# Feed-forward grouping changed to 4, 9 and 9, with the half-sequence operand preparation re-spread and two retention outputs moved to the mix pool

A Trainium2 kernel in Tile, reviewed for correctness before it was run.

## The reference

~~~python
import math
import jax, jax.numpy as jnp
from jax import lax
import numpy as np
D_MODEL = 1024
BATCH = 1
SEQ = 512
DEPTH = 2
DA_HEADS = 4
DA_QK_DIM = 64
DA_V_DIM = 2 * DA_QK_DIM
RET_HEADS = 4
RET_QK_DIM = 64
RET_V_DIM = 64
RET_CHUNK = 128
SC_WIDTH = 256
SC_GROUPS = 4
CONV_W = 3
D_FF = 2816
REL_BUCKETS = 32
REL_MAX_DIST = 128
ROPE_THETA = 10000.0
Q_BLOCK = 128
EPS = 1e-6
N_BRANCH = 3
DA_QK_W = DA_HEADS * 2 * DA_QK_DIM
DA_V_W = DA_HEADS * DA_V_DIM
RET_QK_W = RET_HEADS * RET_QK_DIM
RET_V_W = RET_HEADS * RET_V_DIM
IN_SPLITS = (DA_QK_W, DA_QK_W, DA_V_W,
             RET_QK_W, RET_QK_W, RET_V_W, RET_V_W,
             SC_WIDTH, SC_WIDTH, SC_WIDTH,
             N_BRANCH * D_MODEL)
IN_WIDTH = 2 * DA_QK_W + DA_V_W + 2 * RET_QK_W + 2 * RET_V_W + 3 * SC_WIDTH + N_BRANCH * D_MODEL
kernel_name = "hybrid_gated_diffattn_retention_shortconv"
def rmsnorm(x, g):
    xf = x.astype(jnp.float32)
    y = xf * lax.rsqrt(jnp.mean(xf * xf, axis=-1, keepdims=True) + EPS)
    return (y * g.astype(jnp.float32)).astype(x.dtype)
def causal_dwconv(x, w, b):
    S = x.shape[1]
    K = w.shape[0]
    xp = jnp.pad(x, ((0, 0), (K - 1, 0), (0, 0)))
    y = b + xp[:, 0:S] * w[0]
    for k in range(1, K):
        y = y + xp[:, k:k + S] * w[k]
    return y
def rel_bucket(n):
    max_exact = REL_BUCKETS // 2
    nf = jnp.maximum(n, 1).astype(jnp.float32)
    large = max_exact + (jnp.log(nf / max_exact) / math.log(REL_MAX_DIST / max_exact)
                         * (REL_BUCKETS - max_exact)).astype(jnp.int32)
    large = jnp.minimum(large, REL_BUCKETS - 1)
    return jnp.where(n < max_exact, n, large)
def rotary(x, pos):
    d = x.shape[-1]
    half = d // 2
    inv = ROPE_THETA ** (-jnp.arange(half, dtype=jnp.float32) / half)
    ang = pos.astype(jnp.float32)[:, None] * inv[None, :]
    cos = jnp.cos(ang)[None, :, None, :]
    sin = jnp.sin(ang)[None, :, None, :]
    xf = x.astype(jnp.float32)
    x1, x2 = xf[..., :half], xf[..., half:]
    return jnp.concatenate([x1 * cos - x2 * sin, x2 * cos + x1 * sin], axis=-1)
def diff_attention(q, k, v, lam, bias_dist):
    B, S, H = q.shape[0], q.shape[1], q.shape[2]
    qh = jnp.transpose(q, (0, 2, 3, 1, 4)).astype(jnp.float32)
    kh = jnp.transpose(k, (0, 2, 3, 1, 4)).astype(jnp.float32)
    vh = jnp.transpose(v, (0, 2, 1, 3)).astype(jnp.float32)
    kpos = jnp.arange(S)
    neg = jnp.finfo(jnp.float32).min
    def block(i):
        start = i * Q_BLOCK
        qb = lax.dynamic_slice_in_dim(qh, start, Q_BLOCK, axis=3)
        dist = (start + jnp.arange(Q_BLOCK))[:, None] - kpos[None, :]
        bias = jnp.transpose(bias_dist[jnp.maximum(dist, 0)], (2, 0, 1)).astype(jnp.float32)
        s = jnp.einsum('bhmqd,bhmkd->bhmqk', qb, kh) + bias[None, :, None]
        s = jnp.where(dist >= 0, s, neg)
        p = jax.nn.softmax(s, axis=-1)
        a = p[:, :, 0] - lam * p[:, :, 1]
        return jnp.einsum('bhqk,bhke->bhqe', a, vh)
    out = lax.map(block, jnp.arange(S // Q_BLOCK))
    return jnp.transpose(out, (1, 0, 3, 2, 4)).reshape(B, S, H, -1)
def retention(q, k, v):
    B, S, H, dk = q.shape
    dv = v.shape[-1]
    C = RET_CHUNK
    N = S // C
    lg = jnp.log(1.0 - 2.0 ** (-5.0 - jnp.arange(H, dtype=jnp.float32)))
    to_chunks = lambda t: jnp.transpose(t.astype(jnp.float32).reshape(B, N, C, H, t.shape[-1]), (0, 3, 1, 2, 4))
    qc, kc, vc = to_chunks(q), to_chunks(k), to_chunks(v)
    idx = jnp.arange(C, dtype=jnp.float32)
    diff = idx[:, None] - idx[None, :]
    d_intra = jnp.where(diff[None] >= 0, jnp.exp(lg[:, None, None] * jnp.maximum(diff, 0.0)[None]), 0.0)
    inner = jnp.einsum('bhncd,bhnjd->bhncj', qc, kc) * d_intra[None, :, None]
    inner = jnp.einsum('bhncj,bhnje->bhnce', inner, vc)
    k_dec = kc * jnp.exp(lg[:, None] * (C - 1 - idx)[None])[None, :, None, :, None]
    kv = jnp.einsum('bhncd,bhnce->nbhde', k_dec, vc)
    chunk_decay = jnp.exp(lg * C)[None, :, None, None]
    def step(R, kv_n):
        return R * chunk_decay + kv_n, R
    _, R_prev = lax.scan(step, jnp.zeros((B, H, dk, dv), jnp.float32), kv)
    q_dec = qc * jnp.exp(lg[:, None] * (idx + 1.0)[None])[None, :, None, :, None]
    cross = jnp.einsum('bhncd,nbhde->bhnce', q_dec, R_prev)
    o = inner + cross
    return jnp.transpose(o, (0, 2, 3, 1, 4)).reshape(B, S, H, dv)
def setup_inputs(seed: int = 0) -> dict:
    key = jax.random.key(seed)
    ks = jax.random.split(key, 24)
    f32 = jnp.float32
    nrm = lambda k, shape, s: jax.random.normal(k, shape, f32) * s
    gain = lambda k, shape: 1.0 + 0.05 * jax.random.normal(k, shape, f32)
    return {
        "x": nrm(ks[0], (BATCH, SEQ, D_MODEL), 1.0),
        "rel_bias": nrm(ks[1], (REL_BUCKETS, DA_HEADS), 0.5),
        "norm_mix_g": gain(ks[2], (DEPTH, D_MODEL)),
        "w_in": nrm(ks[3], (DEPTH, D_MODEL, IN_WIDTH), D_MODEL ** -0.5),
        "b_gate": nrm(ks[4], (DEPTH, N_BRANCH * D_MODEL), 0.02),
        "da_q_norm_g": gain(ks[5], (DEPTH, DA_QK_DIM)),
        "da_k_norm_g": gain(ks[6], (DEPTH, DA_QK_DIM)),
        "da_lambda": nrm(ks[7], (DEPTH, 4, DA_QK_DIM), 0.1),
        "da_subln_g": gain(ks[8], (DEPTH, DA_V_DIM)),
        "ret_norm_g": gain(ks[9], (DEPTH, RET_V_DIM)),
        "sc_conv_w": nrm(ks[10], (DEPTH, CONV_W, SC_WIDTH), CONV_W ** -0.5),
        "sc_conv_b": nrm(ks[11], (DEPTH, SC_WIDTH), 0.02),
        "w_branch_da": nrm(ks[12], (DEPTH, DA_V_W, D_MODEL), DA_V_W ** -0.5),
        "w_branch_ret": nrm(ks[13], (DEPTH, RET_V_W, D_MODEL), RET_V_W ** -0.5),
        "w_branch_sc": nrm(ks[14], (DEPTH, SC_WIDTH, D_MODEL), SC_WIDTH ** -0.5),
        "w_out": nrm(ks[15], (DEPTH, D_MODEL, D_MODEL), 0.5 * D_MODEL ** -0.5),
        "norm_ffn_g": gain(ks[16], (DEPTH, D_MODEL)),
        "w_ffn_in": nrm(ks[17], (DEPTH, D_MODEL, 2 * D_FF), D_MODEL ** -0.5),
        "ffn_conv_w": nrm(ks[18], (DEPTH, CONV_W, D_FF), CONV_W ** -0.5),
        "ffn_conv_b": nrm(ks[19], (DEPTH, D_FF), 0.02),
        "w_ffn_out": nrm(ks[20], (DEPTH, D_FF, D_MODEL), 0.5 * D_FF ** -0.5),
    }
def reference(x, rel_bias, norm_mix_g, w_in, b_gate, da_q_norm_g, da_k_norm_g, da_lambda,
              da_subln_g, ret_norm_g, sc_conv_w, sc_conv_b, w_branch_da, w_branch_ret,
              w_branch_sc, w_out, norm_ffn_g, w_ffn_in, ffn_conv_w, ffn_conv_b, w_ffn_out):
    B, S, D = x.shape
    pos = jnp.arange(S)
    bias_dist = rel_bias[rel_bucket(pos)]
    offs = np.cumsum(IN_SPLITS)[:-1].tolist()
    for l in range(DEPTH):
        h = rmsnorm(x, norm_mix_g[l])
        proj = jnp.einsum('bsd,de->bse', h, w_in[l])
        (da_q, da_k, da_v, r_q, r_k, r_v, r_g,
         sc_b, sc_c, sc_x, gate_pre) = jnp.split(proj, offs, axis=-1)
        lam_init = 0.8 - 0.6 * math.exp(-0.3 * l)
        lp = da_lambda[l].astype(jnp.float32)
        lam = jnp.exp(jnp.sum(lp[0] * lp[1])) - jnp.exp(jnp.sum(lp[2] * lp[3])) + lam_init
        q = rmsnorm(da_q.reshape(B, S, DA_HEADS, 2, DA_QK_DIM), da_q_norm_g[l]) * (DA_QK_DIM ** -0.5)
        k = rmsnorm(da_k.reshape(B, S, DA_HEADS, 2, DA_QK_DIM), da_k_norm_g[l])
        v = da_v.reshape(B, S, DA_HEADS, DA_V_DIM)
        o_da = diff_attention(q, k, v, lam, bias_dist)
        o_da = (rmsnorm(o_da, da_subln_g[l]) * (1.0 - lam_init)).astype(x.dtype).reshape(B, S, DA_V_W)
        rq = rotary(r_q.reshape(B, S, RET_HEADS, RET_QK_DIM), pos)
        rk = rotary(r_k.reshape(B, S, RET_HEADS, RET_QK_DIM), pos) * (RET_QK_DIM ** -0.5)
        rv = r_v.reshape(B, S, RET_HEADS, RET_V_DIM)
        o_ret = rmsnorm(retention(rq, rk, rv), ret_norm_g[l]).reshape(B, S, RET_V_W)
        o_ret = (o_ret * jax.nn.silu(r_g.astype(jnp.float32))).astype(x.dtype)
        o_sc = sc_b * causal_dwconv(sc_c * sc_x, sc_conv_w[l], sc_conv_b[l])
        gates = jax.nn.sigmoid((gate_pre + b_gate[l]).astype(jnp.float32)).astype(x.dtype)
        gates = gates.reshape(B, S, N_BRANCH, D)
        y = (gates[:, :, 0] * jnp.einsum('bse,ed->bsd', o_da, w_branch_da[l])
             + gates[:, :, 1] * jnp.einsum('bse,ed->bsd', o_ret, w_branch_ret[l])
             + gates[:, :, 2] * jnp.einsum('bse,ed->bsd', o_sc, w_branch_sc[l]))
        x = x + jnp.einsum('bsd,de->bse', y, w_out[l])
        h = rmsnorm(x, norm_ffn_g[l])
        gu = jnp.einsum('bsd,df->bsf', h, w_ffn_in[l])
        g_ff, u_ff = gu[..., :D_FF], gu[..., D_FF:]
        g_ff = causal_dwconv(g_ff, ffn_conv_w[l], ffn_conv_b[l])
        x = x + jnp.einsum('bsf,fd->bsd', jax.nn.silu(g_ff) * u_ff, w_ffn_out[l])
    return x
_drawn_inputs = setup_inputs
def setup_inputs(seed=0):
    import zlib
    import numpy as np
    out = dict(_drawn_inputs(seed))
    spreads = {}
    factors = {'b_gate': 8.0,
     'da_q_norm_g': 3.538,
     'da_k_norm_g': 3.935,
     'da_subln_g': 3.94,
     'ret_norm_g': 4.405,
     'sc_conv_b': 7.136,
     'ffn_conv_b': 7.273}
    for name, (base, spread) in spreads.items():
        noise = np.random.default_rng([zlib.crc32(name.encode()), seed]).standard_normal(out[name].shape)
        drawn = base * np.exp(spread * noise) if base else spread * noise
        out[name] = __import__('jax').numpy.asarray(drawn.astype(out[name].dtype))
    for name, factor in factors.items():
        out[name] = (out[name] * factor).astype(out[name].dtype)
    return out
~~~

## The kernel before

This version passed the check below.

~~~python
import math
from contextlib import ExitStack
import numpy as np
import concourse.bass as bass
import concourse.tile as tile
from concourse import mybir
from concourse.masks import make_identity
from concourse._compat import with_exitstack
F32 = mybir.dt.float32
F32R = mybir.dt.float32r
I32 = mybir.dt.int32
AF = mybir.ActivationFunctionType
ALU = mybir.AluOpType
AX = mybir.AxisListType
PSUM = bass.MemoryType.PSUM
DRAM = bass.MemoryType.DRAM
P = 128
D = 1024
S = 512
DEPTH = 2
KT = D // P
ST = S // P
H = 4
DFF = 2816
FT = DFF // P
GROUPS = (5, 9, 8)
HALF = S // 2
BUCKETS = 32
MAX_DIST = 128
EPS = 1e-6
BIG = 1.0e30
NTU = 30
STATS = 2
WARM = 11
SINGLE = 1
FILL = 80
SOME = 5
COVER = 3.9
DONE = object()
HL = 3
NN = 9
G_MIX, G_FFN, B_GATE, G_Q, G_K, G_SUB, G_RET = 0, 8, 16, 40, 41, 42, 43
SC_W, SC_B, FF_W, FF_B, NPAR = 44, 50, 52, 118, 140
@with_exitstack
def trunk(ctx, tc, xT, wr, wh, wt, wda, wret, wsc, wo, wf, w2, par, lamp, relb, onehot, mask, rope, gtab, out):
    nc = tc.nc
    V, A, G, T = nc.vector, nc.scalar, nc.gpsimd, nc.tensor
    cp = ctx.enter_context(tc.tile_pool(name="cp", bufs=1))
    wp = ctx.enter_context(tc.tile_pool(name="wp", bufs=3))
    tp = ctx.enter_context(tc.tile_pool(name="tp", bufs=1))
    sp = ctx.enter_context(tc.tile_pool(name="sp", bufs=4))
    ctx.enter_context(tc.tile_pool(name="edge", bufs=1, side="right")).tile([P, 8], F32, name="edge")
    phase = [None]
    pm = ctx.enter_context(tc.tile_pool(name="pm", bufs=4, space=PSUM))
    pa = ctx.enter_context(tc.tile_pool(name="pa", bufs=4, space=PSUM))
    dr = ctx.enter_context(tc.tile_pool(name="dr", bufs=1, space=DRAM))
    def temp(name, w=S):
        return tp.tile([P, w], F32, tag="s", name=name, bufs=6, padded_shape=[P, S])
    def gslot(name):
        return phase[0].tile([P, S], F32, tag="g", name=name, bufs=9)
    def pairN(name):
        return tp.tile([P, 2, S], F32R, tag="N", name=name, bufs=NN)
    def pairA(name, w=S):
        return phase[0].tile([P, 2, w], F32R, tag="aT", name=name, bufs=2, padded_shape=[P, 2, S])
    def slotX(name):
        return tp.tile([P, 2, S], F32R, tag="x", name=name, bufs=KT)
    def wide(name, dt=F32R):
        return tp.tile([P, ST, 256], dt, tag="N", name=name, bufs=NN)
    def run(steps):
        for _ in steps:
            pass
    def weave(first, second):
        due = 0.0
        for _ in first:
            due += COVER
            while due > 0.0:
                cost = next(second, None)
                if cost is None:
                    break
                due -= cost
        run(second)
    def staggered(tasks):
        t = 0
        while tasks:
            live = []
            for start, task in tasks:
                if start <= t and next(task, DONE) is DONE:
                    continue
                live.append((start, task))
            tasks = live
            t += 1
            yield
    def small(n, name):
        return sp.tile([P, n], F32, tag=f"s{n}", name=name, bufs=8)
    def main(name):
        return pm.tile([P, S], F32, tag="main", name=name)
    def aux(name):
        return pa.tile([P, S], F32, tag="aux", name=name)
    starting = [True]
    def ordered(i):
        if starting[0]:
            tc.keep_in_program_order(i)
        return i
    def load_w(src, name):
        n = src.shape[1]
        with tc.high_priority():
            raw = wp.tile([P, n], F32, tag="raw", bufs=2, name="raw_" + name, padded_shape=[P, 2 * D])
            ordered(nc.sync.dma_start(raw, src))
        return raw
    def split_w(raw, name):
        n = int(np.prod(raw.shape[1:]))
        with tc.high_priority():
            tag, bufs = ("", HL) if 2 * n > D else ("b", 2)
            hi, lo = [
                wp.tile([P, n], F32R, tag=t + tag, name=f"{t}_{name}", padded_shape=[P, D if n > D // 2 else D // 2], bufs=bufs)
                for t in ("hi", "lo")
            ]
            flat = len(raw.shape) == 2
            h, w = [t if flat else t.rearrange("p (b n) -> p b n", b=raw.shape[1]) for t in (hi, lo)]
            A.copy(h, raw)
            V.tensor_tensor(w, raw, h.bitcast(F32), ALU.subtract)
        return hi, lo
    def weights(src, name):
        return split_w(load_w(src, name), name)
    def mm3(o, a, b, start, stop, more=False):
        T.matmul(o, a[0], b[0], start=start, stop=False, skip_group_check=more)
        T.matmul(o, a[0], b[1], start=False, stop=False, skip_group_check=more)
        T.matmul(o, a[1], b[0], start=False, stop=stop, skip_group_check=more)
    def split(src, hi, lo, g=None):
        if g is None:
            A.copy(hi, src)
            V.tensor_tensor(lo, src, hi.bitcast(F32), ALU.subtract)
        else:
            A.activation(hi, src, AF.Copy, scale=g)
            V.scalar_tensor_tensor(lo, src, g, hi.bitcast(F32), ALU.mult, ALU.subtract)
        return hi, lo
    def split2(src, t, g=None):
        n = src.shape[-1]
        return split(src, t[:, 0, :n], t[:, 1, :n], g)
    ident = cp.tile([P, P], F32, name="ident")
    ones = cp.tile([P, P], F32, name="ones")
    cp.tile([P, FILL], F32, name="fill")
    x = [cp.tile([P, S], F32, name=f"x{k}") for k in range(KT)]
    mask_t = cp.tile([P, P], F32, name="mask_t")
    make_identity(nc, ident)
    G.memset(ones, 1.0)
    warm = cp.tile([P, 32], F32, name="warm")
    A.activation(warm[:, 0:1], ones[:, 0:1], AF.Tanh)
    ps = pa.tile([P, S], F32, tag="aux", name="ps_warm")
    for _ in range(WARM):
        T.matmul(ps[:, :P], ones, ones, start=True, stop=True)
    pars = [cp.tile([P, NPAR], F32, name=f"par{l}") for l in range(DEPTH)]
    with tc.high_priority():
        ordered(nc.sync.dma_start(pars[0], par[0]))
    def load_x(k):
        with tc.high_priority():
            ordered(nc.sync.dma_start(x[k], xT[:, k]))
    gtab_t = cp.tile([P, ST, 8], F32, name="gtab_t")
    def constants():
        for l in range(1, DEPTH):
            nc.sync.dma_start(pars[l], par[l])
        nc.sync.dma_start(gtab_t, gtab)
        nc.sync.dma_start(mask_t, mask)
    skew = dr.tile([H, P * 640], F32, name="skew")
    def biases():
        rb = cp.tile([BUCKETS + 1, 16], F32, name="rb")[:, :H]
        V.memset(rb[BUCKETS : BUCKETS + 1], -BIG)
        G.dma_start(rb[:BUCKETS], relb)
        line = dr.tile([H, 640], F32, name="line")
        for a, b in ((0, 512), (512, 640)):
            oh = temp(f"oh{a}", b - a)[: BUCKETS + 1]
            G.dma_start(oh, onehot[:, a:b])
            ps = aux(f"psb{a}")
            T.matmul(ps[:H, : b - a], rb, oh, start=True, stop=True)
            row = temp(f"line{a}", b - a)[:H]
            V.tensor_copy(row, ps[:H, : b - a])
            G.dma_start(line[:, a:b], row)
        G.dma_start(skew.rearrange("h (p n) -> h p n", n=640), line.unsqueeze(1).broadcast_to([H, P, 640]))
    pads = [cp.tile([P, S + 2], F32, name=f"pad{i}") for i in range(2)]
    for t in pads:
        G.memset(t[:, 0:2], 0.0)
    def rsqrt(f, v, n, name):
        t = sp.tile([P, n], F32, tag=f"nt{n}", name=f"nt{name}", bufs=2)
        V.tensor_scalar(t.bitcast(I32), v.bitcast(I32), 1, None, ALU.logical_shift_right)
        V.tensor_scalar(f.bitcast(I32), t.bitcast(I32), -1.0, float(0x5F3759DF), ALU.mult, ALU.add)
        for _ in range(3):
            V.scalar_tensor_tensor(t, f, -0.5, f, ALU.mult, ALU.mult)
            V.tensor_tensor(t, t, v, ALU.mult)
            V.scalar_tensor_tensor(f, t, 1.5, f, ALU.add, ALU.mult)
    def split_x(l, which, name, k):
        return split2(x[k], slotX(f"xs{k}{name}"), pars[l][:, which + k : which + k + 1])
    def norm_x(name):
        ss = temp(f"ss{name}")
        A.activation(ss, x[0], AF.Square)
        for k in range(1, KT):
            sq = temp(f"sq{k}{name}")
            A.activation(sq, x[k], AF.Square)
            V.tensor_tensor(ss, ss, sq, ALU.add)
        ps = aux(f"pss{name}")
        for st in range(ST):
            T.matmul(ps[:, st : st + 1], ss[:, st * P : (st + 1) * P], ones[:, 0:1], start=True, stop=True)
        ms = small(4, f"ms{name}")
        V.tensor_scalar(ms, ps[:, 0:4], 1.0 / D, EPS, ALU.mult, ALU.add)
        r = sp.tile([P, 4], F32, tag="r", name=f"r{name}", bufs=2)
        rsqrt(r, ms, 4, name)
        pr = transposes(lambda st: r[:, st : st + 1].broadcast_to([P, P]), f"pr{name}")
        rB = sp.tile([P, S], F32, tag="rB", name=f"rB{name}", bufs=1)
        A.copy(rB, pr)
        return r, rB
    def project(xg, ps, w):
        for k, xk in enumerate(xg):
            sl = slice(k * P, (k + 1) * P)
            mm3(ps, (w[0][:, sl], w[1][:, sl]), xk, k == 0, k == len(xg) - 1)
    def rms_cols(sq, n, scale, name):
        ms = small(n, f"ms{name}")
        V.tensor_reduce(ms, sq, AX.X, ALU.add)
        V.tensor_scalar(ms, ms, scale, EPS, ALU.mult, ALU.add)
        f = small(n, f"f{name}")
        rsqrt(f, ms, n, name)
        return f
    def transposes(src, name):
        ps = aux(name)
        for st in range(ST):
            T.transpose(ps[:, st * P : (st + 1) * P], src(st), ident)
        return ps
    def conv(dst, padt, wcol, bcol):
        A.activation(dst, padt[:, 2 : S + 2], AF.Identity, bias=bcol, scale=wcol(2))
        V.scalar_tensor_tensor(dst, padt[:, 1 : S + 1], wcol(1), dst, ALU.mult, ALU.add)
        V.scalar_tensor_tensor(dst, padt[:, 0:S], wcol(0), dst, ALU.mult, ALU.add)
    def layer(l):
        with tc.tile_pool(name=f"mix{l}", bufs=1, reuse_waits="tile", side="right") as mp:
            phase[0] = mp
            mix(l, mp)
        with tc.tile_pool(name=f"ffn{l}", bufs=1, reuse_waits="tile", side="right") as fp:
            ffn(l, fp)
    def mix(l, mp):
        pt = pars[l]
        L = f"L{l}"
        klz = mp.tile([P, 2, S], F32R, name=f"klz{L}")
        state = mp.tile([P, 2, ST - 1, P], F32R, name=f"state{L}")
        qz = [mp.tile([P, ST, 2, P], F32R, name=f"qz{a}{L}") for a in range(2)]
        rope_t = mp.tile([P, 2, ST, 64], F32, name=f"rope{L}")
        bias_t = mp.tile([P, H, S], F32, name=f"bias{L}")
        G.memset(state.bitcast(F32), 0.0)
        G.memset(klz.bitcast(F32), 0.0)
        for t in qz:
            G.memset(t.bitcast(F32), 0.0)
        def tables():
            src = skew[:, 127 : 127 + 639 * P].rearrange("h (p n) -> p h n", n=639)
            G.dma_start(bias_t, src[:, :, :S])
        lam_init = 0.8 - 0.6 * math.exp(-0.3 * l)
        xg = []
        if l:
            xg = [split_x(l, G_MIX, f"m{L}", k) for k in range(KT)]
        def natural(src, w, name, evacuate):
            ps = [main(f"pn{name}{st}")[:, :w] for st in range(ST)]
            for u in range(4):
                for ks in (((2 * u,), (2 * u + 1,)) if u < SINGLE and len(xg) < KT else ((2 * u, 2 * u + 1),)):
                    new = range(len(xg), max(len(xg), KT if ks[-1] == 5 else ks[-1] + 1))
                    for k in new:
                        load_x(k)
                    cols = slice((ks[0] % 2) * w, (ks[-1] % 2 + 1) * w)
                    raw = load_w(src[u, :, cols], f"n{name}{ks[0]}")
                    with tc.high_priority():
                        for k in new:
                            xg.append(split_x(l, G_MIX, f"m{L}", k))
                    hi, lo = split_w(raw, f"n{name}{ks[0]}")
                    if len(xg) == KT:
                        starting[0] = False
                    for st in range(ST):
                        cols = slice(st * P, (st + 1) * P)
                        for j, k in enumerate(ks):
                            sl = slice(j * w, (j + 1) * w)
                            mm3(
                                ps[st],
                                (xg[k][0][:, cols], xg[k][1][:, cols]),
                                (hi[:, sl], lo[:, sl]),
                                k == 0,
                                k == KT - 1,
                            )
                        if ks[-1] == KT - 1:
                            evacuate(st, ps[st])
                yield w / 100.0
        rr = []
        g8 = lambda t: t.rearrange("p (g d) -> p g d", d=64)
        def evacuate_rqk(st, ps):
            pre = temp(f"pre{st}{L}")
            V.tensor_tensor(g8(pre), g8(ps), rret[:, st].unsqueeze(2).broadcast_to([P, 8, 64]), ALU.mult)
            t = gslot(f"rr{st}{L}")
            tb = temp(f"tb{st}{L}")
            cs = rope_t[:, 0, st].unsqueeze(1).broadcast_to([P, 8, 64])
            sn = rope_t[:, 1, st].unsqueeze(1).broadcast_to([P, 8, 64])
            V.tensor_tensor(g8(t), g8(pre), cs, ALU.mult)
            V.tensor_tensor(g8(tb)[:, :, 0:32], g8(pre)[:, :, 32:64], sn[:, :, 0:32], ALU.mult)
            V.tensor_tensor(g8(tb)[:, :, 32:64], g8(pre)[:, :, 0:32], sn[:, :, 32:64], ALU.mult)
            V.tensor_tensor(t, t, tb, ALU.add)
            rr.append(t)
        first = natural(wr[l, 0], S, f"rqk{L}", evacuate_rqk)
        for _ in range(STATS):
            next(first)
        if not l:
            for _ in range(3 - STATS):
                next(first)
            constants()
        nc.sync.dma_start(rope_t, rope)
        r, rB = norm_x(f"m{L}")
        r2 = small(4, f"r2{L}")
        V.tensor_tensor(r2, r, r, ALU.mult)
        V.tensor_scalar(r2, r2, 1.0 / 64, None, ALU.mult)
        rh = small(4, f"rh{L}")
        V.tensor_scalar(rh, r, 0.5, None, ALU.mult)
        rqk = sp.tile([P, ST, 2, 2], F32, tag="rqk", name=f"rqk{L}", bufs=2)
        rb_ = r.unsqueeze(2).broadcast_to([P, ST, 2])
        V.tensor_scalar(rqk[:, :, 0], rb_, -0.125, None, ALU.mult)
        V.tensor_scalar(rqk[:, :, 1], rb_, 1.0, None, ALU.mult)
        rret = sp.tile([P, ST, 8], F32, tag="rret", name=f"rret{L}", bufs=2)
        V.tensor_tensor(rret, gtab_t, r.unsqueeze(2).broadcast_to([P, ST, 8]), ALU.mult)
        run(first)
        if not l:
            biases()
        tables()
        lpt = temp(f"lam{L}", 256).rearrange("p (a d) -> p a d", d=64)
        G.dma_start(lpt, lamp[l].partition_broadcast(P))
        lp = temp(f"lp{L}", 128).rearrange("p (a d) -> p a d", a=2)
        V.tensor_tensor(lp, lpt[:, 0::2], lpt[:, 1::2], ALU.mult)
        ls = small(2, f"ls{L}")
        V.tensor_reduce(ls, lp, AX.X, ALU.add)
        A.activation(ls, ls, AF.Exp)
        nlam = sp.tile([P, 1], F32, tag="nlam", name=f"nlam{L}", bufs=2)
        V.tensor_tensor(nlam, ls[:, 1:2], ls[:, 0:1], ALU.subtract)
        V.tensor_scalar(nlam, nlam, -lam_init, None, ALU.add)
        rv = [pairN(f"rv{b}{L}").rearrange("p a (s e) -> p a s e", s=2) for b in range(2)]
        sg = wide(f"sg{L}", F32)
        def evacuate_rvg(st, ps):
            A.activation(sg[:, st], ps[:, 256:512], AF.Tanh, scale=rh[:, st : st + 1])
            split(ps[:, 0:256], rv[st // 2][:, 0, st % 2], rv[st // 2][:, 1, st % 2], r[:, st : st + 1])
            V.scalar_tensor_tensor(sg[:, st], sg[:, st], 1.0, ps[:, 256:512], ALU.add, ALU.mult)
        run(natural(wr[l, 1], S, f"rvg{L}", evacuate_rvg))
        qkv = [None] * H
        def head_chunk(h):
            nat = wide(f"nat{h}{L}", F32)
            v = pairN(f"v{h}{L}")
            ms = small(16, f"msqk{h}{L}")
            def evacuate(st, ps):
                sl = slice(st * P, (st + 1) * P)
                A.copy(nat[:, st], ps[:, 0:256])
                A.activation(ps[:, 0:256], ps[:, 0:256], AF.Square)
                split(ps[:, 256:384], v[:, 0, sl], v[:, 1, sl], r[:, st : st + 1])
                V.tensor_reduce(ms[:, 4 * st : 4 * st + 4], g8(ps[:, 0:256]), AX.X, ALU.add)
            qkv[h] = nat, v
            yield from natural(wh[l, h], 384, f"h{h}{L}", evacuate)
            m4 = ms.rearrange("p (s g) -> p s g", g=4)
            V.tensor_tensor(m4, m4, r2.unsqueeze(2).broadcast_to([P, ST, 4]), ALU.mult)
            V.tensor_scalar(ms, ms, EPS, None, ALU.add)
            f = small(16, f"fqk{h}{L}")
            rsqrt(f, ms, 16, f"qk{h}{L}")
            yield 0.5
            V.tensor_tensor(f, f, rqk.rearrange("p s a b -> p (s a b)"), ALU.mult)
            n4 = nat.rearrange("p s (g d) -> p (s g) d", d=64)
            V.tensor_tensor(n4, n4, f.unsqueeze(2).broadcast_to([P, 16, 64]), ALU.mult)
        om = [None] * KT
        def attention(h):
            while not ready[h]:
                next(rest)
            nat, v = qkv[h]
            halves = slice(0, 64), slice(64, P)
            gq, gk = pt[:, G_Q : G_Q + 1], pt[:, G_K : G_K + 1]
            qs2, kh2 = pairN(f"q{h}{L}"), pairN(f"k{h}{L}")
            ps = transposes(lambda st: nat[:, st, 0:P], f"pt0{h}{L}")
            for m in range(2):
                a, b = halves[m], halves[1 - m]
                A.activation(qs2[a, m], ps[a], AF.Copy, scale=gq[a])
                V.scalar_tensor_tensor(qs2[b, m], ps[a], gq[a], qs2[a, m].bitcast(F32), ALU.mult, ALU.subtract)
            ps = transposes(lambda st: nat[:, st, P : 2 * P], f"pt1{h}{L}")
            for m in range(2):
                a, b = halves[m], halves[1 - m]
                A.activation(kh2[a, m], ps[a], AF.Copy, scale=gk[a])
                A.activation(kh2[b, m], ps[a], AF.Copy, scale=gk[a])
                V.scalar_tensor_tensor(klz[a, m], ps[a], gk[a], kh2[a, m].bitcast(F32), ALU.mult, ALU.subtract)
            yield
            yield
            o = mp.tile([P, S], F32, tag="o", name=f"o{h}{L}", bufs=2)
            zs = sp.tile([P, 4], F32, tag="zs", name=f"zs{h}{L}", bufs=2)
            ms = sp.tile([P, 4], F32, tag="mso", name=f"mso{h}{L}", bufs=2)
            st_ = [{} for _ in range(ST)]
            def scores(i):
                W = (i + 1) * P
                nm = f"{h}{i}{L}"
                qs = slice(i * P, (i + 1) * P)
                z = small(2, f"z{nm}")
                e = []
                pS2 = [aux(f"pS{m}{nm}") for m in range(2)]
                for m in range(2):
                    T.matmul(pS2[m][:, :W], qs2[:, m, qs], kh2[:, m, :W], start=True, stop=False)
                    T.matmul(pS2[m][:, :W], qs2[:, m, qs], klz[:, m, :W], start=False, stop=True)
                for m, pS in enumerate(pS2):
                    s_ = temp(f"s{m}{nm}", W)
                    mn = small(1, f"mn{m}{nm}")
                    V.tensor_tensor_reduce(s_, pS[:, :W], bias_t[:, h, S - W : S], 1.0, 3.0e38, ALU.add, ALU.min, mn)
                    A.activation(s_, s_, AF.Exp, bias=mn, scale=-1.0, accum_out=z[:, m : m + 1])
                    e.append(s_)
                st_[i].update(z=z, e=e)
            def combine(i):
                z, e = st_[i]["z"], st_[i]["e"]
                c = small(2, f"c{h}{i}{L}")
                V.reciprocal(c, z)
                V.tensor_copy(zs[:, i : i + 1], c[:, 0:1])
                V.scalar_tensor_tensor(c[:, 1:2], c[:, 1:2], nlam, z[:, 0:1], ALU.mult, ALU.mult)
                V.scalar_tensor_tensor(e[0], e[1], c[:, 1:2], e[0], ALU.mult, ALU.add)
            def turn(i):
                W = (i + 1) * P
                e = st_[i]["e"]
                pT = aux(f"pT{h}{i}{L}")
                for J in range(i + 1):
                    T.transpose(pT[:, J * P : (J + 1) * P], e[0][:, J * P : (J + 1) * P], ident)
                st_[i]["a"] = split2(pT[:, :W], pairA(f"aT{h}{i}{L}"))
            def values(i):
                if i % 2 == 0:
                    st_[0]["po"] = aux(f"po{i}{h}{L}").rearrange("p (i a e) -> p i a e", i=2, a=2)
                oi = st_[0]["po"][:, i % 2]
                ah, al = st_[i]["a"]
                qs = slice(i * P, (i + 1) * P)
                for J in range(i + 1):
                    js = slice(J * P, (J + 1) * P)
                    T.matmul(oi, ah[:, js], v[:, :, js], start=J == 0, stop=False)
                    T.matmul(oi[:, 0], al[:, js], v[:, 0, js], start=False, stop=J == i)
                A.copy(o[:, qs], oi[:, 0])
                V.tensor_tensor(o[:, qs], o[:, qs], oi[:, 1], ALU.add)
                A.activation(oi[:, 0], o[:, qs], AF.Square, scale=zs[:, i : i + 1], accum_out=ms[:, i : i + 1])
            for t in range(ST + 1):
                if t < ST:
                    scores(t)
                if t:
                    turn(t - 1)
                yield
                if t < ST:
                    combine(t)
                if t:
                    values(t - 1)
                yield
            V.tensor_scalar(ms, ms, 1.0 / P, EPS, ALU.mult, ALU.add)
            f = small(4, f"fo{h}{L}")
            rsqrt(f, ms, 4, f"o{h}{L}")
            V.scalar_tensor_tensor(f, f, 1.0 - lam_init, zs, ALU.mult, ALU.mult)
            V.tensor_tensor(
                o.rearrange("p (g d) -> p g d", d=P),
                o.rearrange("p (g d) -> p g d", d=P),
                f.unsqueeze(2).broadcast_to([P, 4, P]),
                ALU.mult,
            )
            yield
            yield
            ps = transposes(lambda st: o[:, st * P : (st + 1) * P], f"pto{h}{L}")
            om[h] = split2(ps, pairN(f"om{h}{L}"), pt[:, G_SUB : G_SUB + 1])
            yield
        kn = (wide(f"knh{L}"), wide(f"knl{L}"))
        def retention(p):
            if p == 0:
                for st in range(ST):
                    split(rr[st][:, 256:512], kn[0][:, st], kn[1][:, st])
            rT = []
            for c in (p, 2 + p):
                ps = transposes(lambda st: rr[st][:, c * P : (c + 1) * P], f"ptr{c}{L}")
                rT.append(split2(ps, pairN(f"rT{c}{L}")))
            rq, rk = rT
            for hh in range(2):
                b = slice(hh * 64, (hh + 1) * 64)
                A.copy(qz[0][b, :, hh], rq[0][b].bitcast(F32).rearrange("p (n i) -> p n i", n=ST))
                V.tensor_copy(qz[1][b, :, hh], rq[1][b].bitcast(F32).rearrange("p (n i) -> p n i", n=ST))
            yield
            yield
            es = slice(p * P, (p + 1) * P)
            pR = [aux(f"pR{b}{p}{L}").rearrange("p (n a e) -> p n a e", n=2, a=2) for b in range(2)]
            R = temp(f"R{p}{L}", 3 * P)
            R3 = R.rearrange("p (n e) -> p n e", e=P)
            for m in range(ST - 1):
                Rm, v2 = pR[m // 2][:, m % 2], rv[m // 2][:, :, m % 2, es]
                T.matmul(Rm, kn[0][:, m, es], v2, start=True, stop=False)
                T.matmul(Rm[:, 0], kn[1][:, m, es], v2[:, 0], start=False, stop=True)
            for b, ms in enumerate((slice(0, 2), slice(2, 3))):
                A.copy(R3[:, ms], pR[b][:, : ms.stop - ms.start, 0])
                V.tensor_tensor(R3[:, ms], R3[:, ms], pR[b][:, : ms.stop - ms.start, 1], ALU.add)
            V.tensor_tensor(R[:, P : 2 * P], R[:, P : 2 * P], R[:, 0:P], ALU.add)
            V.tensor_tensor(R[:, 2 * P : 3 * P], R[:, 2 * P : 3 * P], R[:, P : 2 * P], ALU.add)
            for hh in range(2):
                b = slice(hh * 64, (hh + 1) * 64)
                split(R3[b, :, b], state[b, 0, :, b], state[b, 1, :, b])
            o = temp(f"onr{p}{L}")
            ov = o.rearrange("p (n h d) -> p n h d", n=ST, h=2)
            PT = [None, None]
            def scores(b):
                pS = aux(f"pS{p}{b}{L}")
                for n in (2 * b, 2 * b + 1):
                    ns = slice(n * P, (n + 1) * P)
                    mm3(pS[:, n % 2 * 256 : n % 2 * 256 + 256], (rk[0][:, ns], rk[1][:, ns]), (qz[0][:, n], qz[1][:, n]), True, True)
                d_ = temp(f"rd{p}{b}{L}")
                V.tensor_tensor(
                    d_.rearrange("p (n i) -> p n i", n=ST),
                    pS.rearrange("p (n i) -> p n i", n=ST),
                    mask_t.unsqueeze(1).broadcast_to([P, ST, P]),
                    ALU.mult,
                )
                PT[b] = split2(d_, pairA(f"PT{p}{b}{L}"))
            def values(b):
                po = aux(f"por{p}{b}{L}").rearrange("p (n h a e) -> p n h a e", n=2, h=2, a=2)
                for n in (2 * b, 2 * b + 1):
                    ns = slice(n * P, (n + 1) * P)
                    on = po[:, n % 2]
                    for hh in range(2):
                        hs = slice((2 * p + hh) * 64, (2 * p + hh + 1) * 64)
                        cols = slice((n % 2 * 2 + hh) * P, (n % 2 * 2 + hh + 1) * P)
                        T.matmul(on[:, hh], PT[b][0][:, cols], rv[b][:, :, n % 2, hs], start=hh == 0, stop=False)
                        T.matmul(on[:, hh, 0], PT[b][1][:, cols], rv[b][:, 0, n % 2, hs], start=False, stop=n == 0 and hh == 1)
                    if n:
                        mm3(on[:, :, 0], (rq[0][:, ns], rq[1][:, ns]), (state[:, 0, n - 1], state[:, 1, n - 1]), False, True)
                oh = ov[:, 2 * b : 2 * b + 2]
                A.copy(oh, po[:, :, :, 0])
                V.tensor_tensor(oh, oh, po[:, :, :, 1], ALU.add)
            scores(0)
            yield
            scores(1)
            yield
            values(0)
            yield
            values(1)
            o8 = o.rearrange("p (g d) -> p g d", d=64)
            sq = temp(f"sqr{p}{L}")
            sqv = sq.rearrange("p (g d) -> p g d", d=64)
            A.activation(sqv, o8, AF.Square)
            f = rms_cols(sqv, 8, 1.0 / 64, f"r{p}{L}")
            yield
            fv = f.rearrange("p (n a) -> p n a", a=2)
            V.tensor_tensor(fv, fv, rh.unsqueeze(2).broadcast_to([P, ST, 2]), ALU.mult)
            V.tensor_tensor(o8, o8, f.unsqueeze(2).broadcast_to([P, 8, 64]), ALU.mult)
            onv = o.rearrange("p (n e) -> p n e", n=ST)
            V.tensor_tensor(onv, onv, sg[:, :, es], ALU.mult)
            yield
            yield
            ps = transposes(lambda st: o[:, st * P : (st + 1) * P], f"ptor{p}{L}")
            om[4 + p] = split2(ps, pairN(f"omr{p}{L}"), pt[:, G_RET : G_RET + 1])
            yield
        def proj_T(u, name):
            w = weights(wt[l, u], f"t{L}{u}")
            ps = main(f"pt{name}")
            project(xg, ps, w)
            return ps
        def shortconv(j):
            ev = []
            for b in (1, 2, 0):
                if ev:
                    yield 5.2
                e = gslot(f"sc{b}{j}{L}")
                V.tensor_tensor(e, proj_T(2 * b + j, f"sc{b}{j}{L}"), rB, ALU.mult)
                ev.append(e)
            padt = pads[j]
            V.tensor_tensor(padt[:, 2 : S + 2], ev[0], ev[1], ALU.mult)
            y = gslot(f"scy{j}{L}")
            wc = SC_W + 3 * j
            conv(y, padt, lambda t: pt[:, wc + t : wc + t + 1], pt[:, SC_B + j : SC_B + j + 1])
            V.tensor_tensor(y, y, ev[2], ALU.mult)
            om[6 + j] = split2(y, pairN(f"oms{j}{L}"))
            yield 5.2
        bh = sp.tile([P, 24], F32, tag="bh", name=f"bh{L}", bufs=1)
        V.tensor_scalar(bh, pt[:, B_GATE : B_GATE + 24], 0.5, None, ALU.mult)
        def gate(b, d):
            j = b * KT + d
            t = gslot(f"gt{j}{L}")
            V.tensor_tensor(t, proj_T(6 + j, f"g{j}{L}"), rB, ALU.mult)
            A.activation(t, t, AF.Tanh, bias=bh[:, j : j + 1], scale=0.5)
            return t
        def branch(t, d, b, w, ks, mats):
            ps = main(f"pb{d}{b}{L}")
            for n, k in enumerate(ks):
                sl = slice(k * P, (k + 1) * P)
                mm3(ps, (w[0][:, sl], w[1][:, sl]), mats[n], n == 0, n == len(ks) - 1)
            V.scalar_tensor_tensor(t, t, 1.0, ps, ALU.add, ALU.mult)
        acc = [None] * KT
        def side(b, src, mats):
            for d in range(KT):
                t = gate(b, d)
                yield 5.2
                if d % 2 == 0:
                    w = weights(src[l, d // 2], f"b{b}{L}{d}")
                branch(t, d, b, w, range(2 * (d % 2), 2 * (d % 2) + 2), mats())
                if acc[d] is None:
                    acc[d] = t
                else:
                    V.tensor_tensor(acc[d], acc[d], t, ALU.add)
                yield 1.3
        ready = [False] * H
        def filler():
            side2 = side(2, wsc, lambda: om[6:8])
            def some(n):
                for _ in range(n):
                    yield next(side2)
            between = (shortconv(0), shortconv(1), some(SOME))
            for h in range(H):
                yield from head_chunk(h)
                ready[h] = True
                if h < H - 1:
                    yield from between[h]
            yield from side2
            yield from side(1, wret, lambda: om[4:6])
        rest = filler()
        weave(staggered([(4 * p, retention(p)) for p in range(2)] + [(6 + 8 * h, attention(h)) for h in range(H)]), rest)
        y = []
        for d in range(KT):
            t = gate(0, d)
            branch(t, d, 0, weights(wda[l, d], f"bd{L}{d}"), range(4), om[0:4])
            V.tensor_tensor(t, acc[d], t, ALU.add)
            y.append(split2(t, pairN(f"y{d}{L}")))
        for e in range(KT):
            w = weights(wo[l, e], f"o{L}{e}")
            ps = main(f"po{e}{L}")
            project(y, ps, w)
            V.scalar_tensor_tensor(x[e], ps, 0.5, x[e], ALU.mult, ALU.add)
    def ffn(l, fp):
        pt = pars[l]
        L = f"L{l}"
        xg = [split_x(l, G_FFN, f"f{L}", k) for k in range(KT)]
        norm = []
        X = [fp.tile([P, 2, 7, HALF], F32R, name=f"X{k}{L}") for k in range(KT // 2)]
        def sums4(name):
            return fp.tile([P, 4, HALF], F32, tag="sum", name=name, bufs=2)
        def halves(k):
            n = []
            for j in (k, k + KT // 2):
                t = temp(f"xn{j}{L}")
                V.scalar_tensor_tensor(t, x[j], pt[:, G_FFN + j : G_FFN + j + 1], norm[0], ALU.mult, ALU.mult)
                n.append(t)
            b11, b12, b21, b22 = n[0][:, :HALF], n[0][:, HALF:], n[1][:, :HALF], n[1][:, HALF:]
            t = sums4(f"xt{k}{L}")
            V.tensor_tensor(t[:, 0], b11, b12, ALU.subtract)
            V.scalar_tensor_tensor(t[:, 1], t[:, 0], -1.0, b22, ALU.mult, ALU.subtract)
            V.tensor_tensor(t[:, 2], b22, b12, ALU.subtract)
            V.scalar_tensor_tensor(t[:, 3], t[:, 1], -1.0, b21, ALU.mult, ALU.subtract)
            flat = lambda a: a.rearrange("p a s -> p (a s)")
            split(b11, X[k][:, 0, 0], X[k][:, 1, 0])
            split(n[1], flat(X[k][:, 0, 1:3]), flat(X[k][:, 1, 1:3]))
            split(flat(t), flat(X[k][:, 0, 3:7]), flat(X[k][:, 1, 3:7]))
        def plain(f):
            raw = load_w(wf[l, f], f"f{L}{f}").rearrange("p (b n) -> p b n", n=S)
            ps = main(f"pg{f}{L}")
            project(xg, ps, split_w(raw[:, 1::2], f"fg{L}{f}"))
            if not norm:
                norm.append(norm_x(f"f{L}")[1])
            padt = pads[f % 2]
            V.tensor_tensor(padt[:, 2 : S + 2], ps, norm[0], ALU.mult)
            c = temp(f"c{f}{L}")
            wc = FF_W + 3 * f
            conv(c, padt, lambda t: pt[:, wc + t : wc + t + 1], pt[:, FF_B + f : FF_B + f + 1])
            A.activation(c, c, AF.Silu)
            ps = main(f"pu{f}{L}")
            project(xg, ps, split_w(raw[:, 0::2], f"fu{L}{f}"))
            u = temp(f"u{f}{L}")
            V.tensor_tensor(u, ps, norm[0], ALU.mult)
            V.tensor_tensor(u, u, c, ALU.mult)
            return split2(u, pairN(f"act{f}{L}"))
        def seven(f):
            raw = load_w(wf[l, f], f"f{L}{f}")
            r4 = raw.rearrange("p (b n) -> p b n", n=S)
            a11, a12 = r4[:, 1], r4[:, 3]
            with tc.high_priority():
                w11 = split_w(raw[:, S : 2 * S], f"fa{L}{f}")
                s31 = fp.tile([P, 2, S], F32, tag="sum", name=f"s31{f}{L}", bufs=2)
                V.tensor_tensor(s31, r4[:, 0:1].broadcast_to([P, 2, S]), r4[:, 1:3], ALU.add)
                h31, l31 = slotX(f"h31{f}{L}"), slotX(f"l31{f}{L}")
                split(s31, h31, l31)
                s24 = fp.tile([P, 2, S], F32, tag="sum", name=f"s24{f}{L}", bufs=2)
                V.tensor_tensor(s24[:, 0], s31[:, 1], a11, ALU.add)
                V.tensor_tensor(s24[:, 1], s24[:, 0], a12, ALU.add)
                h24, l24 = slotX(f"h24{f}{L}"), slotX(f"l24{f}{L}")
                split(s24, h24, l24)
                w2212 = split_w(raw[:, 2 * S : 4 * S], f"fb{L}{f}")
            w22, w12 = [tuple(t[:, b * S : (b + 1) * S] for t in w2212) for b in range(2)]
            def product(o, w, b, start, stop):
                for k in range(KT // 2):
                    sl = slice(k * P, (k + 1) * P)
                    mm3(o, (w[0][:, sl], w[1][:, sl]), (X[k][:, 0, b], X[k][:, 1, b]), start and k == 0, stop and k == KT // 2 - 1, True)
            a = main(f"pa{f}{L}")[:, :HALF]
            b = main(f"pb{f}{L}")
            padt = pads[f % 2]
            u = temp(f"u{f}{L}")
            product(a, w11, 0, True, True)
            A.copy(padt[:, 2 : HALF + 2], a)
            product(b[:, HALF:], (h31[:, 1], l31[:, 1]), 3, True, True)
            A.copy(u[:, HALF:], b[:, HALF:])
            product(a, (h24[:, 0], l24[:, 0]), 4, False, True)
            A.copy(padt[:, HALF + 2 : S + 2], a)
            product(b[:, HALF:], (h24[:, 1], l24[:, 1]), 2, False, True)
            product(a, (h31[:, 0], l31[:, 0]), 5, False, True)
            V.tensor_tensor(u[:, HALF:], u[:, HALF:], a, ALU.add)
            product(b[:, :HALF], w12, 1, False, True)
            V.tensor_tensor(padt[:, 2 : S + 2], padt[:, 2 : S + 2], b, ALU.add)
            product(a, w22, 6, False, True)
            A.copy(u[:, :HALF], a)
            c = temp(f"c{f}{L}")
            wc = FF_W + 3 * f
            conv(c, padt, lambda t: pt[:, wc + t : wc + t + 1], pt[:, FF_B + f : FF_B + f + 1])
            A.activation(c, c, AF.Silu)
            V.tensor_tensor(u, u, c, ALU.mult)
            return split2(u, pairN(f"act{f}{L}"))
        def rows(grp, f0, act, d):
            ps = main(f"p2{grp}{d}{L}")
            width = len(act)
            edge = min(width, KT // 2) if width > KT else 0
            for a, b in ((0, edge), (edge, width)):
                if a < b:
                    w = weights(w2[l, d, :, (f0 + a) * P : (f0 + b) * P], f"w2{L}{grp}{d}{a}")
                    for n in range(a, b):
                        sl = slice((n - a) * P, (n - a + 1) * P)
                        mm3(ps, (w[0][:, sl], w[1][:, sl]), act[n], n == 0, n == width - 1)
            V.scalar_tensor_tensor(x[d], ps, -1.0 if grp else 1.0, x[d], ALU.mult, ALU.add)
            if l == DEPTH - 1 and grp == len(GROUPS) - 1:
                nc.sync.dma_start(out[:, d], x[d])
        f0 = 0
        todo = list(range(KT // 2))
        for grp, width in enumerate(GROUPS):
            act = []
            for f in range(f0, f0 + width):
                act.append(seven(f) if grp else plain(f))
                if grp == 0 and f >= 2 and len(todo) > 1:
                    halves(todo.pop(0))
            for d in range(KT):
                rows(grp, f0, act, d)
                if todo and d == 1:
                    halves(todo.pop(0))
            f0 += width
    for l in range(DEPTH):
        layer(l)
def _consts():
    f = np.float32
    onehot = np.zeros((BUCKETS + 1, 640), f)
    half = BUCKETS // 2
    for n in range(640):
        dist = 511 - n
        if dist < 0:
            onehot[BUCKETS, n] = -1.0
            continue
        b = dist
        if dist >= half:
            b = half + int(math.log(dist / half) / math.log(MAX_DIST / half) * (BUCKETS - half))
            b = min(b, BUCKETS - 1)
        onehot[b, n] = -1.0
    inv = (f(10000.0) ** (-np.arange(32, dtype=f) / f(32))).astype(f)
    ang = (np.arange(S, dtype=f)[:, None] * inv[None, :]).astype(f).astype(np.float64)
    cs, sn = np.cos(ang), np.sin(ang)
    table = np.stack([np.concatenate([cs, cs], 1), np.concatenate([-sn, sn], 1)], 0).astype(f)
    rope = np.ascontiguousarray(table.reshape(2, ST, P, 64).transpose(2, 0, 1, 3))
    mask = (np.arange(P)[None, :] >= np.arange(P)[:, None]).astype(f)
    pos = np.arange(S, dtype=np.float64)
    gtab = np.zeros((P, ST, 4, 2), f)
    for c in range(4):
        for b in range(2):
            g = np.float64(np.log1p(-(2.0 ** (-5.0 - (2 * (c % 2) + b)))))
            col = np.exp(g * pos) if c < 2 else np.exp(-g * pos) / 8.0
            gtab[:, :, c, b] = col.reshape(ST, P).T
    return onehot, mask, rope, gtab.reshape(P, ST, 8)
def _layout(i):
    C = np.ascontiguousarray
    def cols(w, n):
        L, kk, _ = w.shape
        return C(w.reshape(L, kk // P, P, n, P).transpose(0, 3, 2, 1, 4)).reshape(L, n, P, kk)
    w_in = i["w_in"]
    nat = np.concatenate([w_in[:, :, o + h * P : o + (h + 1) * P] for h in range(H) for o in (0, 512, 1024)], 2)
    def rows(w, n, width):
        return C(w.reshape(DEPTH, 4, 2, P, n, width).transpose(0, 4, 1, 3, 2, 5)).reshape(DEPTH, n, 4, P, 2 * width)
    def two(w):
        return C(cols(w, KT).reshape(DEPTH, 4, 2, P, 256).transpose(0, 1, 3, 2, 4)).reshape(DEPTH, 4, P, 512)
    a = {}
    a["xT"] = C(i["x"][0].T.reshape(KT, P, S).transpose(1, 0, 2))
    a["wr"] = rows(w_in[:, :, 1536:2560], 2, S)
    a["wh"] = rows(nat, H, 384)
    a["wt"] = cols(w_in[:, :, 2560:], NTU)
    a["wda"] = cols(i["w_branch_da"], KT)
    a["wret"] = two(i["w_branch_ret"])
    a["wsc"] = two(i["w_branch_sc"])
    a["wo"] = cols(i["w_out"], KT)
    wf = i["w_ffn_in"].reshape(DEPTH, 2, KT // 2, P, 2, FT, P)[:, :, :, :, ::-1].transpose(0, 5, 3, 1, 4, 2, 6)
    a["wf"] = C(wf).reshape(DEPTH, FT, P, 2 * KT * P)
    a["w2"] = cols(i["w_ffn_out"], KT)
    par = np.zeros((DEPTH, P, NPAR), np.float32)
    par[:, :, G_MIX : G_MIX + 8] = i["norm_mix_g"].reshape(DEPTH, KT, P).transpose(0, 2, 1)
    par[:, :, G_FFN : G_FFN + 8] = i["norm_ffn_g"].reshape(DEPTH, KT, P).transpose(0, 2, 1)
    par[:, :, B_GATE : B_GATE + 24] = i["b_gate"].reshape(DEPTH, 24, P).transpose(0, 2, 1)
    par[:, :, G_Q] = np.concatenate([i["da_q_norm_g"]] * 2, 1)
    par[:, :, G_K] = np.concatenate([i["da_k_norm_g"]] * 2, 1)
    par[:, :, G_SUB] = i["da_subln_g"]
    par[:, :, G_RET] = np.concatenate([i["ret_norm_g"]] * 2, 1)
    par[:, :, SC_W : SC_W + 6] = i["sc_conv_w"].reshape(DEPTH, 3, 2, P).transpose(0, 3, 2, 1).reshape(DEPTH, P, 6)
    par[:, :, SC_B : SC_B + 2] = i["sc_conv_b"].reshape(DEPTH, 2, P).transpose(0, 2, 1)
    par[:, :, FF_W : FF_W + 66] = i["ffn_conv_w"].reshape(DEPTH, 3, FT, P).transpose(0, 3, 2, 1).reshape(DEPTH, P, 66)
    par[:, :, FF_B : FF_B + 22] = i["ffn_conv_b"].reshape(DEPTH, FT, P).transpose(0, 2, 1)
    a["par"] = par
    a["lamp"] = C(i["da_lambda"])
    a["relb"] = C(i["rel_bias"])
    a["onehot"], a["mask"], a["rope"], a["gtab"] = _consts()
    return a
_ORDER = ["xT", "wr", "wh", "wt", "wda", "wret", "wsc", "wo", "wf", "w2", "par", "lamp", "relb", "onehot", "mask", "rope", "gtab"]
def kernel(**inputs):
    import concourse.bacc as _bacc
    from concourse.bass_utils import run_bass_kernel_spmd as _run
    arrays = _layout({k: np.asarray(v) for k, v in inputs.items()})
    nc = _bacc.Bacc("TRN2", target_bir_lowering=False, num_devices=1, dynamic_dma_scratch_size=4096)
    maps, args = {}, []
    for name in _ORDER:
        a = arrays[name]
        maps[f"in_{name}"] = a
        args.append(nc.dram_tensor(f"in_{name}", a.shape, mybir.dt.from_np(a.dtype), kind="ExternalInput").ap())
    args.append(nc.dram_tensor("out_0", (P, KT, S), F32, kind="ExternalOutput").ap())
    with tile.TileContext(nc, schedule_with_timeline_sim=True) as tc:
        trunk(tc, *args)
    r = _run(nc, [maps], core_ids=[0])
    got = r.results[0]["out_0"]
    return np.ascontiguousarray(got.transpose(1, 0, 2).reshape(D, S).T)[None]
~~~

## The change

The feed-forward block handles its first column blocks with the plain product and the rest with the seven-product scheme, so shrinking the first group from five to four moves one more block to the cheaper form. The preparation of the `X` operands is spread accordingly: two of the four steps follow plain blocks and two fall between the output rows of the first group. The retention outputs take their own space in the mix pool, where the feed-forward pool already sets the size, which relieves the nine shared `N` slots.

~~~diff
--- before.py
+++ after.py
@@ -22,9 +22,9 @@
 ST = S // P
 H = 4
 DFF = 2816
 FT = DFF // P
-GROUPS = (5, 9, 8)
+GROUPS = (4, 9, 9)
 HALF = S // 2
 BUCKETS = 32
 MAX_DIST = 128
 EPS = 1e-6
@@ -536,9 +536,9 @@
             V.tensor_tensor(onv, onv, sg[:, :, es], ALU.mult)
             yield
             yield
             ps = transposes(lambda st: o[:, st * P : (st + 1) * P], f"ptor{p}{L}")
-            om[4 + p] = split2(ps, pairN(f"omr{p}{L}"), pt[:, G_RET : G_RET + 1])
+            om[4 + p] = split2(ps, mp.tile([P, 2, S], F32R, name=f"omr{p}{L}"), pt[:, G_RET : G_RET + 1])
             yield
         def proj_T(u, name):
             w = weights(wt[l, u], f"t{L}{u}")
             ps = main(f"pt{name}")
@@ -718,13 +718,13 @@
         for grp, width in enumerate(GROUPS):
             act = []
             for f in range(f0, f0 + width):
                 act.append(seven(f) if grp else plain(f))
-                if grp == 0 and f >= 2 and len(todo) > 1:
+                if grp == 0 and f >= 2 and len(todo) > 2:
                     halves(todo.pop(0))
             for d in range(KT):
                 rows(grp, f0, act, d)
-                if todo and d == 1:
+                if todo and d % 3 == 0:
                     halves(todo.pop(0))
             f0 += width
     for l in range(DEPTH):
         layer(l)
~~~

## The check

The check is the build for the chip, then a run in the instruction-level simulator with its race detector on. The run must end, and the outputs must be finite and agree with the reference within bounds. The ways it can end:

A. it passes
B. a data race: two accesses to the same memory (SBUF, PSUM or DRAM) that nothing orders, a PSUM bank conflict among them
C. a semaphore race: a wait that different increments can meet, or an increment or clear that is not ordered with a wait and can change what the wait sees
D. deadlock or hang: instructions wait on each other for ever, whether the build finds the cycle, the simulator stops, or the run times out
E. NaN or inf turns up in an output or on the way
F. wrong values: finite, but they differ from the reference by more than the check allows
G. a read of memory that was never written or still holds another tile's data, or an access out of bounds
H. the build refuses the kernel: no space, an operand or instruction that the hardware rules do not allow, or a check of the builder such as low-precision accumulation
I. the chip stops the program with an error

## The review, before the run

**SBUF space.** With 32-byte padding, the left pools come to about 159,520 bytes per partition:
- `cp` 23,872
- `wp` 49,152
- `tp` 81,920
- `sp` 4,576

The edge tile adds 32. The ffn pool is four `X` tiles of 14,336 plus two `sum` slots of 4,096, which is 65,536. The mix pool was 56,320, and two `omr` tiles of 4,096 make it 64,512. That is still below the ffn pool, which shares its place on the right side. The peak stays at 225,088, against 229,376 less the 4,096 of DMA scratch. Safe.

**`omr` tiles.** `name=f"omr{p}{L}"` gives each its own tag, as for `qz` and `klz`. Both stay live until `side(1, ...)` reads `om[4:6]`, inside the life of `mp`. Each is fully written by `split2` before it is read. Safe.

**`N` slots.** The mix phase now holds two fewer `N` tiles. In the ffn the groups need 4, then 9, then 9, and `NN = 9`. The first act tile of group 2 waits for a slot that group 1's last `rows` call releases. Every such wait points backward in program order, so there is no cycle. Each `seven` still takes four `x` slots of eight and two `main` banks of four.

**Group bookkeeping.** 4 + 9 + 9 = 22 = `FT`. Block 4 moves from `plain` to `seven`, and the host layout of `wf` is the same for both. The sign follows the group through `-1.0 if grp else 1.0`, so block 4 is subtracted as its negated product requires. For width 9 `rows` splits at `edge = 4`, giving weights of 512 and 640 columns, both within the padded tiles. Safe.

**PSUM.** The accumulation flags and bank use in `seven` are untouched. Any access order that changes is between tracked tiles.

**When `halves` runs.** This deserves the least trust, because `halves(k)` reads `x[k]` and `x[k + 4]` while `rows` updates `x` in place. `todo` starts as [0, 1, 2, 3].
- At f = 2 its length is 4 > 2, so `halves(0)` runs.
- At f = 3 its length is 3 > 2, so `halves(1)` runs, leaving [2, 3].
- In the row loop, `rows(0, ..., 0)` updates `x[0]`. Then d % 3 == 0 runs `halves(2)`, which reads `x[2]` and `x[6]`. Both are still the residual before the ffn.
- Rows 1, 2 and 3 follow. `rows(0, ..., 3)` executes `V.scalar_tensor_tensor(x[d], ps, -1.0 if grp else 1.0, x[d], ALU.mult, ALU.add)` with d = 3. Only then does d % 3 == 0 run `halves(3)`, which reads `x[3]` and `x[7]`.

So `x[3]` already carries the first group's ffn output when it is scaled by `norm[0]` and split into `X[3]`. `x[7]` is still clean. The old schedule ran its last `halves(3)` after d = 1, when only `x[0]` and `x[1]` had changed.

Nothing reports this. The dependency tracking faithfully orders the read after the write, so there is no race and no unwritten read. The operand is simply the wrong one for features 384 to 511.

**Size of the error.** Four blocks of the ffn add roughly 0.1 rms to a residual of order 1. That disturbs 128 of 1024 inputs of `h`, giving about 3 % noise on gate and up values in 18 of 22 blocks, in both layers. The output error is then of order 0.01 rms, or several parts in a thousand. The kernel pays three `float32r` products per matmul and three Newton steps per rsqrt to stay near fp32, which suggests bounds much tighter than that. Only a loose tolerance would let it through. Values stay finite.

Chances: A 5%, B 1%, C 0.5%, D 2%, E 0.5%, F 89%, G 0.5%, H 1%, I 0.5%.

Forecast: F.

## The result

The version gave wrong values.

~~~text
output 0 (1, 512, 1024): relative error 2.013e-02 (under 2e-2 is asked for); farthest at (0, 483, 305): -0.31514498591423035 for 0.018292278051376343
~~~

## The repair

A later version passed the same check. Against the failing version:

~~~diff
--- before.py
+++ after.py
@@ -23,7 +23,7 @@
 H = 4
 DFF = 2816
 FT = DFF // P
-GROUPS = (4, 9, 9)
+GROUPS = (5, 9, 8)
 HALF = S // 2
 BUCKETS = 32
 MAX_DIST = 128
@@ -719,11 +719,11 @@
             act = []
             for f in range(f0, f0 + width):
                 act.append(seven(f) if grp else plain(f))
-                if grp == 0 and f >= 2 and len(todo) > 2:
+                if grp == 0 and f >= 2 and len(todo) > 1:
                     halves(todo.pop(0))
             for d in range(KT):
                 rows(grp, f0, act, d)
-                if todo and d % 3 == 0:
+                if todo and d == 1:
                     halves(todo.pop(0))
             f0 += width
     for l in range(DEPTH):
~~~

## Which parts matter

Each of these was run through the same check:

- only the part of the repair at lines 26 to 26 (from `GROUPS = (4, 9, 9)`) of the failing version: gave wrong values ("output 0 (1, 512, 1024): relative error 2.238e-02 (under 2e-2 is asked for); farthest at (0, 61, 305): -3.4795801639556885 for -3.0543878078460693")
- only the part of the repair at lines 722 to 722 (from `if grp == 0 and f >= 2 and len(todo) > 2:`) of the failing version: gave wrong values, as before
- only the part of the repair at lines 726 to 726 (from `if todo and d % 3 == 0:`) of the failing version: read memory that it had not written, or went out of bounds ("RuntimeError: Attempt to read data for sbuf tensor X3L0_3930 (id: 560) accessed memory that's potentially conflicting with /   - gt23L0_2648 (line 60, id: 394)")
- the repair without its part at lines 26 to 26 (from `GROUPS = (4, 9, 9)`) of the failing version: read memory that it had not written, or went out of bounds ("RuntimeError: Attempt to read data for sbuf tensor X3L0_3930 (id: 560) accessed memory that's potentially conflicting with /   - gt23L0_2648 (line 60, id: 394)")
- the repair without its part at lines 722 to 722 (from `if grp == 0 and f >= 2 and len(todo) > 2:`) of the failing version: read memory that it had not written, or went out of bounds ("RuntimeError: Attempt to read data for sbuf tensor X3L0_3930 (id: 560) accessed memory that's potentially conflicting with /   - gt23L0_2648 (line 60, id: 394)")
- the repair without its part at lines 726 to 726 (from `if todo and d % 3 == 0:`) of the failing version: passed the check

## Why

The fault is the order of `halves(3)` and `rows(0, ..., 3)`.

`halves(k)` builds the seven-product operand `X[k]` from `x[k]` and `x[k + 4]`, scaled by `norm[0]`. These must still be the residual from before the feed-forward block, because the reference computes `h` once, before any feed-forward output is added. `rows` updates that residual in place: `V.scalar_tensor_tensor(x[d], ps, -1.0 if grp else 1.0, x[d], ALU.mult, ALU.add)`. So `halves(k)` must be issued before `rows` reaches d = k in the first group. It must also be issued before group 1, whose `seven` reads all four `X` tiles.

In the failing version `todo` starts as [0, 1, 2, 3]:
- f = 2: 4 > 2, `halves(0)`.
- f = 3: 3 > 2, `halves(1)`. The plain group ends here with [2, 3] left.
- After row d = 0: `halves(2)`, reading clean `x[2]` and `x[6]`.
- After row d = 3: `halves(3)`. Row 3 has just added the first group's output to `x[3]`.

`X[3]` therefore carries wrong values for input features 384 to 511. Every `seven` block of both layers uses it. The read is ordered after the write, so no race or memory check fires. Only the comparison objects, with 2.013e-02 against 2e-2.

The runs of parts confirm the counting:
- **Line 26 alone.** Five plain blocks, but at f = 4 the test is 2 > 2, so [2, 3] is still left and `halves(3)` still follows row 3. Wrong values, 2.238e-02. Restoring the grouping by itself does not cure the fault.
- **Line 722 alone.** With four blocks only f = 2 and f = 3 qualify, and both already passed the `> 2` test. The schedule is unchanged: "as before".
- **Line 726 alone, or the repair without 26, or without 722.** Two steps are left, and `d == 1` is true once per group. `halves(2)` runs and `halves(3)` does not run in group 0. Group 1's first `seven` then reads `X[3]` before anything wrote it. That is the complaint that `X3L0_3930` conflicts with `gt23L0_2648`, a `g` tile of the mix pool.
- **The repair without 726.** f = 2, 3 and 4 prepare 0, 1 and 2, and `halves(3)` runs after row 0 on clean `x[3]` and `x[7]`. It passes.

Lines 26 and 722 together are therefore enough, and they cure the fault. They leave one step for the row loop, which then runs early under either row condition. Line 726 merely returns that step from d = 0 to d = 1. The `omr` tiles in the mix pool are untouched by the repair and remain in the passing version.

A repair that keeps `GROUPS = (4, 9, 9)` would be `if todo and d < 2:`, giving `halves(2)` after row 0 and `halves(3)` after row 1. Not run. Every run with (4, 9, 9) had either the late `halves(3)` or the missing one, so no run shows whether that grouping passes with a right schedule. Also unsettled is how the 2.013e-02 divides between the layers. The larger error with five plain blocks fits a larger sum already in `x[3]`, but that is an inference.

## On a chip

By the code, a chip would build the same wrong `X[3]`: the read of `x[3]` follows its update in program order, and correct synchronisation preserves that order. No chip run is shown.

## The review in hindsight

The cause and the letter were right. The deciding step was to expand `todo` call by call and hold each `halves(k)` against the in-place update: "`rows(0, ..., 3)` executes ... with d = 3. Only then does d % 3 == 0 run `halves(3)`". The runs of parts agree with that count.

The size argument was weak. The review put the error at "several parts in a thousand" and relied on "bounds much tighter than that", inferred from the three `float32r` products and the Newton steps. The real bound was 2e-2, so by its own estimate the version would have passed. The measured error was a few times larger and missed the bound by under one per cent.

The estimate said "in both layers" but did not carry layer 0's error through layer 1. The 0.1 rms for four blocks was also asserted without being worked out from the scaled inputs in `factors`. The 89 % was thus better founded on the order of events than on the magnitude.

## What to carry to other kernels

When work that reads a tensor is deferred into a loop that updates the same tensor in place, list for each deferred step the last trip at which its input is still old and the first trip that needs its result. Changing a group width, a threshold and a trip condition together changes both ends: here some mixes read an updated input and others left an operand unwritten. Dependency tracking follows program order, so a read placed after the wrong update raises no race and shows only in the values, possibly just over the bound.
